# A change to a kernel

A Trainium2 kernel in Tile. Each change is traced through the code before it is run; then its result is given, and at the end why.

## The inputs

From the reference program:

~~~python
D_MODEL = 1024
BATCH = 1
SEQ = 256
DEPTH = 2
HEAD_DIM = 64
MOBA_HEADS = D_MODEL // (2 * HEAD_DIM)
MOBA_BLOCK = 256
MOBA_TOPK = 3
NSA_HEADS = D_MODEL // (2 * HEAD_DIM)
NSA_KV_GROUPS = 2
NSA_HEADS_PER_GROUP = NSA_HEADS // NSA_KV_GROUPS
NSA_CMP_BLOCK = 32
NSA_CMP_STRIDE = 16
NSA_CMP_HIDDEN = 256
NSA_SLC_BLOCK = 64
NSA_TOPN = 16
NSA_WINDOW = 512
NSA_FORCE_SCORE = 1e6
FOX_HEADS = D_MODEL // HEAD_DIM
D_FF = 4 * D_MODEL
REL_BUCKETS = 32
REL_MAX_DISTANCE = 1024
QUERY_BLOCK = 128
SEQ_ALIGN = MOBA_BLOCK
RMS_EPS = 1e-5
NEG_INF = -1e30
MOBA_W = MOBA_HEADS * HEAD_DIM
NSA_W = NSA_HEADS * HEAD_DIM
NSA_KV_W = NSA_KV_GROUPS * HEAD_DIM
EVEN_SPLITS = (MOBA_W, MOBA_W, MOBA_W, NSA_W) + (NSA_KV_W,) * 6 + (3 * NSA_HEADS,)
EVEN_IN = sum(EVEN_SPLITS)
FOX_W = FOX_HEADS * HEAD_DIM
ODD_SPLITS = (FOX_W, FOX_W, FOX_W, FOX_HEADS)
ODD_IN = sum(ODD_SPLITS)
N_BIAS_HEADS = MOBA_HEADS + NSA_HEADS
DEPTH_2 = 1
D_MIX = D_MODEL
D_POOL = D_MIX // 2
Q_BLOCK = 128
def setup_inputs(seed=0):
    out = dict(first_inputs(seed))
    for name, value in second_inputs(seed + 1).items():
        if name != "x":
            out[name + "_2"] = value
    return out
def setup_inputs(seed=0):
    import zlib
    import numpy as np
    out = dict(_drawn_inputs(seed))
    spreads = {}
    factors = {'mix_norm': 5.207,
     'cmp_pos_k': 8.0,
     'final_norm': 2.842,
     'b_ada_2': 2.908,
     'g_ffn1_2': 7.293,
     'g_mix_2': 4.866,
     'pool_scale_2': 6.509,
     'g_ffn2_2': 7.564}
    for name, (base, spread) in spreads.items():
        noise = np.random.default_rng([zlib.crc32(name.encode()), seed]).standard_normal(out[name].shape)
        drawn = base * np.exp(spread * noise) if base else spread * noise
        out[name] = jnp.asarray(drawn.astype(out[name].dtype))
    for name, factor in factors.items():
        out[name] = (out[name] * factor).astype(out[name].dtype)
    return out
~~~

## The kernel

This version passes the check below. Parts that the changes do not touch are left out, as marked.

~~~python
import math
from collections import deque
from contextlib import ExitStack
import numpy as np
import concourse.bass as bass
import concourse.tile as tile
from concourse import mybir
from concourse._compat import with_exitstack
F32 = mybir.dt.float32
F32R = mybir.dt.float32r
AF = mybir.ActivationFunctionType
OP = mybir.AluOpType
AX = mybir.AxisListType
PSUM = bass.MemoryType.PSUM
DRAM = bass.MemoryType.DRAM
P = 128
S = 256
D = 1024
KT = 8
# ... lines 20 to 34 left out
def _constants():
# ... lines 36 to 39 left out
    mult = ((d <= 128).astype(np.int64) + (d % 4 == 0) + (d % 16 == 0)) * (d >= 0)
# ... lines 41 to 51 left out
    mk = np.zeros((16, 384))
    for j in range(384):
# ... lines 54 to 56 left out
        else:
            mk[:, j] = BIG
    return np.ascontiguousarray(c128), oh.astype(np.float32), mk.astype(np.float32)
@with_exitstack
def tile_two_blocks(ctx, tc, a, out):
    nc = tc.nc
    pe, act, dve, sp, gp_ = nc.tensor, nc.scalar, nc.vector, nc.sync, nc.gpsimd
    since = {}
    def begin():
        since["last"] = nc.cur_bb.bb.instructions[-1]
    def end():
        code = nc.cur_bb.bb.instructions
        start = next(n for n in reversed(range(len(code))) if code[n] is since["last"])
        engines = [x.engine for x in (pe, act, dve, gp_)]
# ... lines 71 to 79 left out
    pool = ctx.enter_context(tc.tile_pool(name="sb", bufs=1))
    psum = ctx.enter_context(tc.tile_pool(name="ps", bufs=1, space=PSUM))
    dram = ctx.enter_context(tc.tile_pool(name="dr", bufs=1, space=DRAM))
    sizes = {}
    tc.sizes = sizes
    def sb(shape, dt=F32, tag=None, bufs=1):
        sizes[tag] = max(sizes.get(tag, 0), bufs * 4 * int(np.prod(shape[1:])))
        return pool.tile(shape, dt, name=tag, tag=tag, bufs=bufs)
    spare = deque(range(8))
    owner = {}
    def bank(name):
        b = spare.popleft()
        t = psum.tile([P, 512], F32, name=name, tag=f"b{b}", bufs=1)
        owner[id(t)] = (b, t)
        return t
    def drop(t):
        spare.append(owner.pop(id(t))[0])
    def rows(ap, t0, n):
        return ap[t0 * P:(t0 + n) * P, :].rearrange("(t p) c -> p t c", p=P)
    specs = []
    def spec(name, parts, kt, cols, direct=False):
        specs.append((name, parts, kt, cols, direct))
    we, wo = a["even_w_in"], a["even_w_out"]
    def cols_of(w, c0, n, t0=0, kt=KT):
        return rows(w, t0, kt)[:, :, c0:c0 + n]
    def spec_cols(name, w, c0, n=256, t0=0, kt=KT):
        spec(name, [(0, cols_of(w, c0, n, t0, kt))], kt, n)
    def spec_out(name, w, order):
        for g in (order[:4], order[4:]):
            for h in range(2):
                spec(name, [(0, rows(w, g[x], 2)[:, :, h * 512:h * 512 + 512], x) for x in (0, 2)], 4, 512)
    def blocks_of(n):
        return [(b, min(8, n - b)) for b in range(0, n, 8)]
    def spec_ffn(tag, first, w2, n):
        bl = blocks_of(n)
        for i in range(len(bl) + 1):
            if i < len(bl):
                first(*bl[i])
            if i >= 1:
                b, m = bl[i - 1]
                for c in range(4):
                    spec_cols(tag + "2", w2, c * 256, 256, b, m)
    def spec_mlp(layer):
        def first(b, m):
            for c in range(b * P, (b + m) * P, 256):
                spec_cols(f"mlp{layer}1", a["mlp_w1"][layer], c)
        spec_ffn(f"mlp{layer}", first, a["mlp_w2"][layer], 32)
    def spec_swi(i):
        def first(b, m):
            for t in range(b, b + m):
                spec(f"swi{i}1", [(0, cols_of(a[f"w{i}_gate_2"], t * P, P)),
                                  (P, cols_of(a[f"w{i}_up_2"], t * P, P))], KT, 256)
        spec_ffn(f"swi{i}", first, a[f"w{i}_down_2"], 22)
    spec_cols("nq", we, 1536)
    spec("kslwn", [(0, cols_of(we, 2304, P)), (P, cols_of(we, 2560, P))], KT, 256)
    for t in (0, 4):
        spec("vslwn", [(0, cols_of(we, 2432, P, t, 4)), (P, cols_of(we, 2688, 152, t, 4))], 4, 280)
# ... lines 137 to 147 stand in the diff
    for c in (3, 2, 1, 0):
        if c == 3:
            for t in (0, 4):
                spec_cols("fv", wf, 2048 + 256 * c, 272, t, 4)
        else:
            spec_cols("fv", wf, 2048 + 256 * c)
        spec_cols("fq", wf, 256 * c)
        spec_cols("fk", wf, 1024 + 256 * c)
    spec_out("fout", a["odd_w_out"], ODD)
# ... lines 157 to 169 stand in the diff
    state = {"next": 0, "loaded": 0}
    todo = deque()
    lows = deque()
    running = []
    def queue(dst, src):
        if "load" in state:
            with tc.issue_after(state["load"]):
                state["load"] = sp.dma_start(dst, src).ins
        else:
            state["load"] = sp.dma_start(dst, src).ins
    def load(i):
        if i >= len(specs):
            return
        name, parts, kt, cols, direct = specs[i]
        t = sb([P, 2048], F32, "raw", RAW)
        v = t[:, :kt * cols].rearrange("p (t c) -> p t c", t=kt)
        cut = [0, 2, 4, 6, kt] if i == 0 else [0, kt]
        for k0, k1 in zip(cut, cut[1:]):
            if k0:
                load_x(k0 // 2)
            for c0, src, *at in parts:
                if at:
                    queue(v[:, at[0]:at[0] + 2, c0:c0 + src.shape[2]], src)
                else:
                    queue(v[:, k0:k1, c0:c0 + src.shape[2]], src[:, k0:k1, :])
        raws[i] = v
    free = set()
    cap = [len(specs)]
    def load_to(limit):
        while state["loaded"] < min(limit + 1, len(specs), cap[0]):
            i = state["loaded"]
            if i >= RAW and i - RAW not in free:
                return
            load(i)
            state["loaded"] += 1
    def release(i):
        free.add(i)
        load_to(len(specs))
    halves = [(i, h) for i, x in enumerate(specs) if not x[4] for h in range(2)]
    unit = {x: u for u, x in enumerate(halves)}
    def conv(u):
        if u >= len(halves):
            return
        i, h = halves[u]
        name, parts, kt, cols, direct = specs[i]
        n = kt // 2
        def ordered(f):
# ... lines 217 to 224 left out
        def high():
# ... lines 226 to 228 left out
            if i:
                state["conva"] = act.activation(his[u], r[0], AF.Copy).ins
        def low():
# ... lines 232 to 235 left out
            else:
                for k in range(0, n, 2):
                    for j in range(h * n + k, h * n + k + 2):
                        split(j, gain["mix0"])
                    state["conva"] = act.activation(his[u][:, k:k + 2], r[0][:, k:k + 2], AF.Copy).ins
# ... lines 241 to 269 left out
    def take(name):
        i = next(x for x in range(len(specs)) if x not in taken and specs[x][0] == name)
        assert all(x in taken or specs[x][4] != specs[i][4] for x in range(i)), name
        taken.add(i)
# ... lines 274 to 282 left out
    def go(g, at=1):
# ... lines 284 to 297 left out
    def later(n, f):
        hooks.append([n, f])
    def poke():
        clock["t"] += 1
        for x in hooks:
            x[0] -= 1
        for x in [x for x in hooks if x[0] <= 0]:
            hooks.remove(x)
            x[1]()
        steps()
        if not state.get("hold"):
            if lows and (not todo or todo[0][0] > lows[0][0]):
                lows.popleft()[1]()
            if todo and halves[todo[0][0]][0] in raws:
                todo.popleft()[1]()
        ada["n"] += 1
        if ada["g"] is not None and ada["on"] and ada["n"] % 3 == 0:
            if not step(ada["g"]):
                ada["g"] = None
    opened = {}
    def push(key, g, at=1):
        opened[key] = opened.get(key, 0) + 1
        def f():
            yield from g
            opened[key] -= 1
        if at is None:
            quads.append(f())
        else:
            go(f(), at)
# ... lines 327 to 337 left out
        pe.matmul(ps, wh, xh, start=start, stop=False, **kw)
        pe.matmul(ps, wh, xl, start=False, stop=False, **kw)
# ... lines 340 to 359 left out
    act.activation(warm, ones[:, 0:1], AF.Copy)
# ... lines 361 to 368 left out
    oh = sb([32, 384], F32, "ev", 3)
    nc.gpsimd.dma_start(oh, a["onehot"])
    mk = sb([16, 384], F32, "ev", 3)
    nc.gpsimd.dma_start(mk, a["maskrow"])
# ... lines 373 to 385 left out
    def late_loads():
        for h in range(2):
            gp_.dma_start(w2k[:, :, 64 * h:64 * h + 64], rows(a["cmp_k_w2"], 0, 2))
        gp_.dma_start(w2v, rows(a["cmp_v_w2"], 0, 2))
    modT = sb([P, 72], F32, "modT")
    def ada_gen():
        cb = sb([P, D], F32, "cb")
        with tc.issue_after(state["load"]):
            sp.dma_start(cb, bass.AP(tensor=a["c_2"].tensor, offset=a["c_2"].offset, ap=[[0, P], [1, D]]))
        act.activation(cb, cb, AF.Silu)
        tiles = {}
# ... lines 397 to 403 left out
        yield
        ld(1)
        yield
        for i in range(72):
# ... lines 408 to 412 left out
            yield
        dve.tensor_tensor(modT, modT, bada, OP.add)
# ... lines 415 to 418 left out
    def split(j, g):
        h, l = cur["h"], cur["l"]
        sa = act.activation(h[:, j, :S], Ht[:, j, :], AF.Copy, scale=g[:, j:j + 1]).ins
# ... lines 422 to 424 left out
    def accumulate(name, t, sq, split_last=False):
        if t == 0:
            acc = sb([P, S], F32, "nv" if name == "ssb" else name)
            cur[name] = [acc]
            gp_.tensor_tensor(acc, sq[:, :S], sq[:, S:], OP.add)
        elif t < 3 or not split_last:
            acc = cur[name][0]
            for j in range(2):
                gp_.tensor_tensor(acc, acc, sq[:, j * S:(j + 1) * S], OP.add)
        else:
            cur[name] += [sq[:, :S], sq[:, S:]]
    def squares(t, fn=None, split_last=False):
# ... lines 437 to 440 left out
        if fn is not None:
            sq = sb([P, 512], F32, "ev", 3)
            for j in range(2):
                act.activation(sq[:, j * S:(j + 1) * S], Ht[:, 2 * t + j, :], AF.Square,
                               scale=fn[:, 2 * t + j:2 * t + j + 1])
            accumulate("ssb", t, sq)
    def first_squares(t):
# ... lines 448 to 453 left out
        if t % 2:
            eng = (gp_, dve)[t // 2]
            acc = sb([P, S], F32, ("ssq", "nv")[t // 2])
            eng.tensor_tensor(acc, sq[:, 0, :], sq[:, 1, :], OP.add)
            for j in (2, 3):
                eng.tensor_tensor(acc, acc, sq[:, j, :], OP.add)
# ... lines 460 to 467 left out
    def mean_sq(ps, ssq, c0):
        for i, x in enumerate(ssq):
            for b in range(2):
                m = pe.matmul(ps[:, c0 + 2 * b:c0 + 2 * b + 2], x[:, b * P:(b + 1) * P], ones[:, 0:2],
                              start=i == 0 and b == 0 and c0 == 0, stop=i == len(ssq) - 1, skip_group_check=True)
        return m.ins
    def rsqrt(v, s, r):
        gp_.tensor_tensor(r, v, mhalf, OP.pow)
        gp_.tensor_tensor(s, r, r, OP.mult)
        gp_.tensor_tensor(s, s, v, OP.mult)
        gp_.tensor_scalar(s, s, -0.5, 1.5, op0=OP.mult, op1=OP.add)
        gp_.tensor_tensor(r, s, r, OP.mult)
    def diag(r):
        dg = sb([P, 2, 2, P], F32R, "sq")
        for b in range(2):
            act.activation(dg[:, 0, b, :], ident, AF.Copy, scale=r[:, b:b + 1])
# ... lines 484 to 486 left out
    def spread(dg, dst):
        ps = bank("r")
        for i in range(2):
            pe.matmul(ps[:, :S], ones_r, dg[:, i].rearrange("p b c -> p (b c)"), start=i == 0, stop=i == 1)
        act.activation(dst, ps[:, :S], AF.Copy)
        drop(ps)
    norm = {"pending": None}
    def stage(*steps):
# ... lines 495 to 504 left out
        for n, f in steps:
            later(n, ordered(f))
        later(steps[-1][0], last)
# ... lines 508 to 512 left out
    def norm_begin(eps, n1=N1, n2=N2):
        n = sb([P, 4, 2], F32, "nat", 2)
        dg = []
        def f1():
            ps = bank("ss")
            mean_sq(ps, cur["ssq"], 0)
            dve.tensor_scalar(n[:, 0], ps[:, 0:4:2], 1.0 / D, eps, op0=OP.mult, op1=OP.add)
# ... lines 520 to 528 left out
    def rb2(p0=0, p1=P):
        return cur["r"][p0:p1, None, :S].to_broadcast([p1 - p0, 2, S])
    def two(ps, p0=0, p1=P):
        return ps[p0:p1, :512].rearrange("p (t s) -> p t s", t=2)
    def gemm_t(name, ps_of, m=P, n=S, shared=False, chunk=4):
# ... lines 534 to 537 left out
        for h in range(2):
            ks = w.half(h)
            for k0 in ks[::chunk]:
                for j in range(nt):
# ... lines 542 to 545 left out
                    if k0 + chunk == ks[-1] + 1:
                        poke()
    def gemm_pair(name, m=P, chunk=4):
        ps = bank("g")
        gemm_t(name, lambda j: ps[:, j * S:(j + 1) * S], m, shared=True, chunk=chunk)
        return ps
    def gemm_nat_more(name):
# ... lines 553 to 555 left out
        for k0 in (0, 4):
            w = take(name)
            for h in range(2):
# ... lines 559 to 564 left out
                poke()
        return pss
    def gemm_nat(name):
        ps = bank("g")
# ... lines 569 to 571 left out
        for h in range(2):
            ks = w.half(h)
            for b in range(2):
# ... lines 575 to 579 left out
                poke()
# ... lines 581 to 584 left out
    def evac_v(ps, v):
        for b in range(2):
            act.activation(v[:, b, :], ps[b][:, :S] if isinstance(ps, list) else ps[:, b * S:(b + 1) * S], AF.Copy,
                           scale=cur["nat"][:, b:b + 1])
        if not isinstance(ps, list):
            drop(ps)
    def evac_q(ps, q):
        dve.scalar_tensor_tensor(q, two(ps), -0.125, rb2(), op0=OP.mult, op1=OP.mult)
        drop(ps)
    def evac_k(ps, k):
        dve.tensor_tensor(k, two(ps), rb2(), OP.mult)
        drop(ps)
    class Out:
# ... lines 598 to 604 left out
        def high(self):
            act.activation(self.oh[:, self.idx:self.idx + 2, :], two(self.ps), AF.Copy)
# ... lines 607 to 611 left out
    def quad(q, k_of, v_of, bias_of, gate_of, o, last, pre=None, quick=False):
        while len(spare) < 4 + room["n"]:
            yield 1
        t, ps = {}, {}
# ... lines 616 to 618 left out
                    t[j, e] = sb([P, 384], F32, "sb", 6)
# ... lines 620 to 630 left out
        for j in range(2):
            for e in range(2):
                if pre is None:
                    t[j, e] = sb([P, 384], F32, "sb", 6)
# ... lines 635 to 637 left out
                dve.tensor_tensor_reduce(x[:, 0:P], p[:, 0:P], b0, 1.0, 3.0e38, OP.add, OP.min, mn[:, 0:1])
                dve.tensor_tensor_reduce(x[:, P:384], p[:, P:384], b1, 1.0, 3.0e38, OP.add, OP.min, mn[:, 1:2])
                act.activation(x[:, 0:P], x[:, 0:P], AF.Exp, scale=-1.0, bias=mn[:, 0:1],
                               accum_out=rr[j][:, 2 * e:2 * e + 1])
                act.activation(x[:, P:384], x[:, P:384], AF.Exp, scale=-1.0, bias=mn[:, 1:2],
                               accum_out=rr[j][:, 2 * e + 1:2 * e + 2])
                drop(p)
            yield 1 if j == 0 or quick else 2
        def scale(j):
# ... lines 647 to 655 left out
        def turn(j, e):
# ... lines 657 to 660 left out
            act.activation(pt[j, e], p[:, :384], AF.Copy)
            drop(p)
        scale(0)
        yield 1
        for j in range(2):
            for e in range(2):
                while len(spare) < 1 + room["n"]:
                    yield 1
                turn(j, e)
                if j == 0 and e == 0:
                    scale(1)
                if not quick or e == 0 and j == 0:
                    yield 1
        yield 1
        while o.ps is None and len(spare) < 1 + room["n"]:
            yield 1
        ps = o.get()
# ... lines 678 to 687 left out
        if last:
            o.high()
            if not quick:
                yield 1
            o.low()
    def out_proj(name, oh, ol, order, needs, done):
        acc = [None] * 4
        def part(c, g):
# ... lines 696 to 711 left out
            if c == 0:
                for h in range(2):
                    settle(needs[2 * g + h])
                    w.half(h)
                    for jj in range(4):
                        product(jj, h)
                        if jj % 2:
                            poke()
# ... lines 720 to 722 left out
            for jj in range(4):
# ... lines 724 to 729 left out
                poke()
# ... lines 731 to 735 left out
    def add_h(j, ps):
        dve.tensor_tensor(Ht[:, j, :], Ht[:, j, :], ps, OP.add)
    def ffn(tag, n, up, done, hold=True):
# ... lines 739 to 741 left out
        for i in range(len(bl) + 1):
            if i < len(bl):
                hh = sb([P, 8, S], F32R, "hh", 2)
                hl = sb([P, 8, S], F32R, "hl", 2)
                hid[i] = (hh, hl)
                up(bl[i][1], hh, hl)
# ... lines 748 to 750 left out
            hh, hl = hid.pop(b)
            m = bl[b][1]
            for t in range(4):
# ... lines 754 to 760 left out
                def part(jj, ks):
                    s = slice(jj * P, (jj + 1) * P)
                    for k in ks:
                        mm3(half(jj), w.h(k, s), w.l(k, s), hh[:, k, :], hl[:, k, :],
                            b == 0 and t < 2 and k == 0, end and k == m - 1, skip_group_check=True)
                    poke()
# ... lines 767 to 786 left out
    def mlp(layer, nextfeed):
# ... lines 788 to 793 left out
        def up(m, hh, hl):
            for c in range(m // 2):
                ps = gemm_pair(f"mlp{layer}1")
                t = sb([P, 512], F32, "ev", 3)
# ... lines 798 to 800 left out
                o = hh[:, 2 * c:2 * c + 2, :].rearrange("p t s -> p (t s)")
                act.activation(o, t, AF.Copy)
                dve.tensor_tensor(hl[:, 2 * c:2 * c + 2, :].rearrange("p t s -> p (t s)"), t, o.bitcast(F32),
                                  OP.subtract)
        def done(j, ps):
# ... lines 806 to 808 left out
            u = sb([P, S], F32, "ev", 3)
            dve.tensor_tensor(u, ps, r2["r"][:, :S], OP.mult)
            dve.tensor_tensor(Ht[:, j, :], Ht[:, j, :], u, OP.add)
# ... lines 812 to 815 left out
    def lagged(g, add):
        wait = []
        def low():
            j = wait.pop()
            h, l = cur["h"], cur["l"]
            sd = dve.scalar_tensor_tensor(l[:, j, :S], Ht[:, j, :], g[:, j:j + 1], h[:, j, :S].bitcast(F32),
                                          op0=OP.mult, op1=OP.subtract).ins
            if j % 2:
                squares(j // 2)
            return sd
        def done(j, ps):
            add(j, ps)
            h = cur["h"]
            if wait:
                low()
            sa = act.activation(h[:, j, :S], Ht[:, j, :], AF.Copy, scale=g[:, j:j + 1]).ins
            wait.append(j)
            if j == KT - 1:
                state.update(hold=False, splita=sa, splitd=low())
        return done
    def feeder(g, fn=None, sh=None):
        def f(t):
            if t is None:
                new_n()
                if sh is not None:
                    h, l = cur["h"], cur["l"]
                    act.activation(h[:, :, 256], sh, AF.Copy)
                    dve.tensor_tensor(l[:, :, 256], sh, h[:, :, 256].bitcast(F32), OP.subtract)
                    dve.memset(h[:, :, 257].bitcast(F32), 0.0)
                    dve.memset(l[:, :, 257].bitcast(F32), 0.0)
            else:
                feed(t, g, fn)
        return f
    def body():
        new_n()
        for u in range(WB - 1):
            conv(u)
        for t in range(4):
            if t < 2:
                force(t)
            first_squares(t)
        norm_begin(1e-5)
        oh_ = sb([P, KT, 258], F32R, "nh", 2)[:, :, :S]
        ol_ = sb([P, KT, 258], F32R, "nl", 2)[:, :, :S]
        T = [sb([P, 8, S], F32, "hh", 2) for _ in range(2)]
        onsa = sb([P, 4, S], F32, "ada", 2)
        pcs = sb([P, 2, P], F32, "pcs")
# ... lines 863 to 889 stand in the diff
        BL = qb[:, 1024:1984].rearrange("p (n c g m) -> p n c g m", n=2, c=16, g=2)
        kd_ = sb([P, 2, 2, S], F32, "ada", 2)
        kd = [kd_[:, 0], kd_[:, 1]]
        nv = sb([P, 2, S], F32, "nv")
        gates = sb([P, 2, 24], F32, "gates")
        ps_q = gemm_pair("nq", chunk=2)
        begin()
        on_norm(lambda: evac_q(ps_q, nq[:, 0]))
        ps_k = gemm_pair("kslwn")
        def put_k():
            for g in range(2):
                for h in range(2):
                    dve.tensor_tensor(kd[g][64 * h:64 * h + 64], two(ps_k, 64 * g, 64 * g + 64),
                                      rb2(64 * g, 64 * g + 64), OP.mult)
            drop(ps_k)
        on_norm(put_k)
        ps_v = gemm_nat_more("vslwn")
        def put_v():
            evac_v(ps_v, nv)
            for b in range(2):
                dve.tensor_scalar(gates[:, b, :], ps_v[b][:, S:280], cur["nat"][:, b:b + 1], None, op0=OP.mult)
                drop(ps_v[b])
            act.activation(gates, gates, AF.Exp, scale=-1.0)
            dve.tensor_scalar(gates, gates, 1.0, None, op0=OP.add)
            dve.reciprocal(gates, gates)
            g = gates[:, 0, :].rearrange("p (h c) -> p h c", c=3)[:, :, 0]
            dve.tensor_tensor(g, g, valid.to_broadcast([P, 8]), OP.mult)
        on_norm(put_v)
        class Partial(Out):
            def high(self):
                act.activation(onsa[:, self.idx:self.idx + 2, :], two(self.ps), AF.Copy)
            def low(self):
                drop(self.ps)
        def nsa(c, br, o):
            return quad(
                nq[:, c], lambda j, e: kd[c][64 * e:64 * e + 64, br, :],
                lambda j, e, b: nv[:, b, 128 * br + 64 * c:128 * br + 64 * c + 64],
                lambda j, e: (T[1][:, 4 * c + 2 * j + e, P:S], T[1][:, 4 * c + 2 * j + e, :]),
                lambda j: gates.rearrange("p b (h c) -> p h b c", c=3)[:, 4 * c + 2 * j:4 * c + 2 * j + 2, :, 1 + br],
                o, br == 1)
        def push_n(c):
            o = Partial(None, None, 2 * c)
            for br in range(2):
                push(("n", c), nsa(c, br, o), None)
# ... lines 934 to 939 stand in the diff
        for g in range(2):
            s = slice(64 * g, 64 * g + 64)
            rbs = r[s, None, :S].to_broadcast([64, 2, S])
            dve.tensor_tensor(X[0:64, g, :, :], two(ps_c, 64 * g, 64 * g + 64), rbs, OP.mult)
            dve.tensor_tensor(X[64:128, g, :, 0:S - 1],
                              two(ps_c, 64 * g, 64 * g + 64)[:, :, 1:S],
                              r[s, None, 1:S].to_broadcast([64, 2, S - 1]), OP.mult)
        drop(ps_c)
        for n, pos in ((0, posk), (1, posv)):
            for g in range(2):
                x = X[:, g, n, :].rearrange("p (n c) -> p c n", c=16)
                gp_.tensor_tensor(BL[:, n, 0:8, g, :], x[:, 0:16:2, 0:15],
                                  pos[:, 0:8, None].to_broadcast([P, 8, 15]), OP.add)
                gp_.tensor_tensor(BL[:, n, 8:16, g, :], x[:, 0:16:2, 1:16],
                                  pos[:, 8:16, None].to_broadcast([P, 8, 15]), OP.add)
        zb = sb([P, 1024], F32, "cb")
        hT = zb[:, 0:512].rearrange("p (g h c) -> p g h c", g=2, h=2)
        vrep = [zb[:, 512 + 256 * g:768 + 256 * g].rearrange("p (q d) -> p q d", q=4) for g in range(2)]
        gp_.memset(zb, 0.0)
        gp_.tensor_copy(Cb[:, :, 0, 0:7], T[1][:, :, 159:256:16])
        gp_.tensor_copy(Cb[:, :, 1, :], T[1][:, :, 31:256:16])
        def compress(n):
            ps = bank("c")
            for half in range(2):
                wt = take("cmp")
                w = wt.raw
                for c in range(8):
                    cc = 8 * half + c
# ... lines 968 to 974 stand in the diff
            dve.memset(t, 0.0)
            for jq in range(4):
                act.activation(t[32 * jq:32 * jq + 30, :], ps[32 * jq:32 * jq + 30, :S], AF.Copy)
            drop(ps)
            return t
        def silu_sum(t):
            p = bank("a")
            for h in range(2):
                pe.matmul(p[:, 32 * h:32 * h + 30], t[:, h * P:(h + 1) * P], sel[:, 0:30], start=True, stop=True)
            e = sb([P, 2, 30], F32, "se", 2)
            src = p[:, 0:64].rearrange("p (h c) -> p h c", h=2)[:, :, 0:30]
            act.activation(e, src, AF.Exp, scale=-1.0)
            dve.tensor_scalar(e, e, 1.0, None, op0=OP.add)
            dve.reciprocal(e, e)
            return p, src, e
        kcT = sb([P, 30], F32, "kcT")
        def space(n):
            return len(spare) >= n + room["n"]
        def cmp_k(t):
            while not space(1):
                yield 1
            p, src, e = silu_sum(t)
            hk = sb([P, 2, 30], F32, "hk")
            dve.tensor_tensor(hk, src, e, OP.mult)
            drop(p)
            yield 2
            while not space(1):
                yield 1
            p = bank("a")
            for h in range(2):
                pe.matmul(p[:, 0:30], w2k[:, h, :], hk[:, h, :], start=h == 0, stop=h == 1)
            dve.tensor_copy(kcT, p[:, 0:30])
            drop(p)
        def cmp_v(t):
            while not space(1):
                yield 1
            p, src, e = silu_sum(t)
            for g in range(2):
                for q in range(4):
                    dve.tensor_tensor(hT[:, g, :, 32 * q:32 * q + 15], src[:, :, 15 * g:15 * g + 15],
                                      e[:, :, 15 * g:15 * g + 15], OP.mult)
            drop(p)
            yield 2
            while not space(1):
                yield 1
            p = bank("a")
            for g in range(2):
# ... lines 1022 to 1028 left out
        def cmp_unit(c, q):
            while not space(2):
                yield 1
# ... lines 1032 to 1040 left out
            for e in range(2):
                src = ps[e][:, :64].rearrange("p (j b n) -> p j b n", j=2, b=2)[:, :, :, 0:15]
                bias = Cb[:, 4 * c + e:4 * c + e + 3:2, :, :]
                dve.tensor_tensor(t[:, e, :, :, :], src, bias, OP.add)
                drop(ps[e])
            t8 = t.rearrange("p e j b n -> p (e j b) n")
            st = sb([P, 3, 8], F32, "cst8", 2)
            dve.tensor_reduce(st[:, 0, :], t8, AX.X, OP.min)
            dve.tensor_tensor(t8, t8, st[:, 0, :, None].to_broadcast([P, 8, 15]), OP.subtract)
            act.activation(t8, t8, AF.Exp, scale=-1.0)
            yield 2
            dve.tensor_reduce(st[:, 1, :], t8, AX.X, OP.add)
            dve.reciprocal(st[:, 2, :], st[:, 1, :])
            for e in range(2):
                for j in range(2):
                    h = 4 * c + 2 * j + e
                    o = 4 * e + 2 * j
                    dve.tensor_tensor(st[:, 2, o:o + 2], st[:, 2, o:o + 2], gates[:, :, 3 * h], OP.mult)
            for e in range(2):
                for j in range(2):
                    hl = 2 * j + e
                    o = 4 * e + 2 * j
                    dve.tensor_tensor(pcs[:, :, 32 * hl:32 * hl + 15], t8[:, o:o + 2, :],
                                      st[:, 2, o:o + 2, None].to_broadcast([P, 2, 15]), OP.mult)
            yield 2
            while not space(1):
                yield 1
            p = bank("a")
            for b in range(2):
                pe.transpose(p[:, b * P:(b + 1) * P], pcs[:, b, :], ident)
            pt = sb([P, S], F32, "ptc", 2)
            act.activation(pt, p[:, :S], AF.Copy)
            drop(p)
            over.add(c)
            yield 2
            while opened["n", c] or not space(1):
                yield 1
            p = bank("a")
            for j in range(2):
                for e in range(2):
                    pe.matmul(p[64 * e:64 * e + 64, j * S:(j + 1) * S], vrep[c][:, 2 * j + e, :], pt, start=j == 0,
                              stop=True, skip_group_check=True)
            o = onsa[:, 2 * c:2 * c + 2, :]
            i = 4 + 2 * c
            dve.tensor_tensor(o, o, two(p), OP.add)
            drop(p)
            act.activation(oh_[:, i:i + 2, :], o, AF.Copy)
            yield 1
            dve.tensor_tensor(ol_[:, i:i + 2, :], o, oh_[:, i:i + 2, :].bitcast(F32), OP.subtract)
# ... lines 1090 to 1104 stand in the diff
                lambda j, e: (T[0][:, 4 * c + 2 * j + e, P:S], T[0][:, 4 * c + 2 * j + e, :]),
                None, Out(oh_, ol_, 2 * c), True, quick=c == 1), None)
        over = set()
        def unit_of(c):
            while opened["c"] or c and 0 not in over:
                yield 1
            yield from cmp_unit(c, nq[:, c])
        for c in range(2):
            moba(c)
        new_n()
        out_proj("eout", oh_, ol_, EVEN, [("o", 0), ("u", 0), ("u", 1), ("o", 1)], lagged(gain["mlp0"], add_h))
        end()
        with tc.issue_after(state["load"]):
            sp.dma_start(cst[:, 128:896], a["c128"][:, 128:896])
            b = a["odd_b_forget"]
            sp.dma_start(bfor, bass.AP(tensor=b.tensor, offset=b.offset, ap=[[0, P], [1, 16]]))
        ada["g"] = ada_gen()
        mlp(0, feeder(gain["mix1"]))
        begin()
        norm_begin(1e-5, 2, 5)
        cumb = [sb([P, 8, S], F32, "hh", 2) for _ in range(2)]
        tri = cmask[:, P:S]
        def forget(ps):
            t = sb([P, 4, 2, 16], F32, "ev", 3)
            lf = [t[:, x] for x in range(4)]
            for b in range(2):
                dve.scalar_tensor_tensor(lf[0][:, b], ps[b][:, S:272], cur["nat"][:, b:b + 1], bfor,
                                         op0=OP.mult, op1=OP.add)
            dve.scalar_tensor_tensor(lf[1], lf[0], -1.0, lf[0], op0=OP.mult, op1=OP.max)
            act.activation(lf[2], lf[1], AF.Exp, scale=-1.0)
            act.activation(lf[2], lf[2], AF.Ln, bias=1.0)
            dve.scalar_tensor_tensor(lf[3], lf[0], 0.0, lf[2], op0=OP.min, op1=OP.subtract)
            for b in range(2):
                drop(ps[b])
            yield 3
            while len(spare) < 2:
                yield 1
            p = bank("a")
            for b in range(2):
                pe.transpose(p[:16, b * P:(b + 1) * P], lf[3][:, b], ident)
            cs = sb([16, 2, S], F32, "ev", 3)
            dve.memset(cs[:, 1], 1.0)
            dve.tensor_tensor_scan(cs[:, 0], cs[:, 1], p[:16, :S], 0.0, OP.mult, OP.add)
            drop(p)
            cd = dram.tile([16, S], F32, name="cd")
            gp_.dma_start(cd, cs[:, 0])
            for x in (3, 2, 1, 0):
                gp_.dma_start(cumb[x // 2][:, 4 * (x % 2):4 * (x % 2) + 4],
                              bass.AP(tensor=cd.tensor, offset=cd.offset + 4 * S * x, ap=[[0, P], [S, 4], [1, S]]))
            mask(3)
        def mask(x):
            part = cumb[x // 2][:, 4 * (x % 2):4 * (x % 2) + 4, P:S]
            gp_.tensor_tensor(part, part, tri[:, None, :].to_broadcast([P, 4, P]), OP.add)
        oh_ = sb([P, KT, 258], F32R, "nh", 2)[:, :, :S]
        ol_ = sb([P, KT, 258], F32R, "nl", 2)[:, :, :S]
        for c in (3, 2, 1, 0):
            first = c == 3
            if first:
# ... lines 1163 to 1167 left out
                later(1, put_v)
                ps_q = gemm_pair("fq")
                on_norm(lambda: evac_q(ps_q, q))
            else:
# ... lines 1172 to 1175 left out
                evac_q(gemm_pair("fq"), q)
                mask(c)
            evac_k(gemm_pair("fk"), k)
            bts = {}
            def pre(j, e, t, c=c, bts=bts):
                h = 4 * c + 2 * j + e
                gp_.tensor_tensor(t[:, 0:P], cumb[h // 8][:, h % 8, 0:P], tri, OP.add)
                bts[j, e] = (t[:, 0:P], cumb[h // 8][:, h % 8, :])
            def attend(c=c, q=q, k=k, v=v, bts=bts, pre=pre):
                push(("f", c), quad(
# ... lines 1186 to 1189 left out
            if first:
                later(5, attend)
# ... lines 1192 to 1199 left out
        def modulation():
# ... lines 1201 to 1203 left out
            for i, n in enumerate(("ffn1", "mix2", "ffn2")):
                dve.scalar_tensor_tensor(gp[:, i, :], modT[:, 24 * i + 8:24 * i + 16], 1.0, gain[n],
                                         op0=OP.add, op1=OP.mult)
# ... lines 1207 to 1218 left out
        def first_norm1():
# ... lines 1220 to 1223 left out
            dve.tensor_scalar(n[:, 0], ps[:, 0:4:2], 1.0 / D, 1e-5, op0=OP.mult, op1=OP.add)
# ... lines 1225 to 1228 left out
            dve.tensor_scalar(n[:, 3], n[:, 3], 1e-6, None, op0=OP.add)
            rsqrt(n[:, 3], n[:, 4], n[:, 5])
            gp_.tensor_tensor(n[:, 6], n[:, 5], n[:, 2], OP.mult)
# ... lines 1232 to 1238 left out
        def first_norm5():
            u = sb([P, S], F32, "ssq")
            spread(dgs[1], u)
            def rescale():
                for j in range(KT):
                    dve.scalar_tensor_tensor(Ht[:, j, :], Ht[:, j, :], gain["final"][:, j:j + 1], u[:, :S],
                                             op0=OP.mult, op1=OP.mult)
                    yield
            go(rescale())
        def first_stage():
            stage((N1, first_norm1), (N2 + 1, first_norm2), (N2 + 2, first_norm3))
            later(N2 + 4, first_norm4)
            later(N2 + 5, first_norm5)
        def swiglu(i, norm, nextfeed):
            m = i - 1
            gi = 0 if i == 1 else 2
            norm()
            def up(mt, hh, hl):
                for c in range(mt):
                    pss = [bank("g"), bank("g")]
                    gemm_t(f"swi{i}1", lambda j: pss[j][:, :258], n=258)
                    on_norm(lambda c=c, pss=pss: evac(c, pss, hh, hl))
            def evac(c, pss, hh, hl):
                r = cur["r"][:, :S]
                bb = sb([P, 2], F32, "bb", 3)
                t = sb([P, 512], F32, "ev", 3)
                for e in range(2):
                    dve.tensor_copy(bb[:, e:e + 1], pss[e][:, 256:257])
                    dve.tensor_tensor(t[:, e * S:(e + 1) * S], pss[e][:, :S], r, OP.mult)
                    drop(pss[e])
                    if e == 0:
                        act.activation(t[:, :S], t[:, :S], AF.Silu, bias=bb[:, 0:1])
                dve.scalar_tensor_tensor(t[:, :S], t[:, S:], bb[:, 1:2], t[:, :S], op0=OP.add, op1=OP.mult)
                act.activation(hh[:, c, :], t[:, :S], AF.Copy)
                dve.tensor_tensor(hl[:, c, :], t[:, :S], hh[:, c, :].bitcast(F32), OP.subtract)
            def done(j, ps):
                if j == 0:
                    nextfeed(None)
                dve.scalar_tensor_tensor(Ht[:, j, :], ps, gt[:, gi, j:j + 1], Ht[:, j, :], op0=OP.mult, op1=OP.add)
                nextfeed(j)
            ffn(f"swi{i}", 22, up, done, i == 1)
        swiglu(1, lambda: first_stage(), feeder(gp[:, 1, :], None, shv[1]))
        oh_ = sb([P, KT, 258], F32R, "nh", 2)[:, :, :S]
        ol_ = sb([P, KT, 258], F32R, "nl", 2)[:, :, :S]
        wpool = sb([P, 4, P], F32, "ada", 2)
        sp.dma_start(wpool, a["w_pool_2"].rearrange("g c d -> c g d"))
        Db = sb([P, 8, S], F32, "hh", 2)
        for h in range(8):
            dve.scalar_tensor_tensor(Db[:, h, :], dist, 2.0 ** -(h + 1), pen, op0=OP.mult, op1=OP.add)
        begin()
        room["n"] = 2
        norm_begin(1e-6)
        def proj(name, put):
            pss = {}
            def of(j):
                pss[j] = bank("g")
                return pss[j][:, :258]
            gemm_t(name, of, n=258)
            for j in range(2):
# ... lines 1298 to 1307 stand in the diff
            pad = 1
            for s in range(gi + 1):
                d = 1 << s
                t = sb([P, 272], F32, "sb", 6)
                dve.tensor_tensor(t[:, pad:], src[:, pad:], src[:, pad - d:272 - d], OP.add)
                src = t
                pad += 2 * d
            pl = sb([P, S], F32, "sb", 6)
# ... lines 1316 to 1322 stand in the diff
            pe.matmul(ps[:, :S], wpool[:, gi, :], pl, start=True, stop=True)
            act.activation(oh_[:, gi, :], ps[:, :S], AF.Copy, scale=pscale[:, gi:gi + 1])
# ... lines 1325 to 1337 stand in the diff
                yield 1
            p = bank("a")
            for b in range(2):
# ... lines 1341 to 1349 stand in the diff
                affine(vt, ps)
                go(v_trans(vt, v, j), 3)
            proj("hv", put_v)
            proj("hq", lambda j, ps: affine(q[:, j, :], ps, -0.125))
            proj("hk", lambda j, ps: affine(k[:, j, :], ps))
            def attend(c=c, q=q, k=k, v=v):
                push(("h", c), quad(
                    q, lambda j, e: k[64 * e:64 * e + 64, j, :],
                    lambda j, e, b: v[:, b, 128 * j + 64 * e:128 * j + 64 * e + 64],
                    lambda j, e: (Db[:, 4 * c + 2 * j + e, P:S], Db[:, 4 * c + 2 * j + e, :]),
                    None, Out(oh_, ol_, 4 + 2 * c), True, quick=c == 1), None)
            on_norm(lambda attend=attend: later(2, attend))
        f = feeder(gp[:, 2, :], None, shv[2])
        def add2(j, ps):
            dve.scalar_tensor_tensor(Ht[:, j, :], ps, gt[:, 1, j:j + 1], Ht[:, j, :], op0=OP.mult, op1=OP.add)
        f(None)
        out_proj("hout", oh_, ol_, range(8), ["pool", "pool", ("h", 0), ("h", 1)], lagged(gp[:, 2, :], add2))
        end()
        Hg = sb([P, KT, 258], F32, "nh", 2)[:, :, :S]
        def last(j):
            if j is None:
                return
            if j >= 6:
                sq = sb([P, S], F32, "sq6" if j == 6 else "sq")
                with tc.high_priority():
                    act.activation(sq, Ht[:, j, :], AF.Square)
                cur["ssq"].append(sq)
            elif j % 2:
                squares(j // 2)
            dve.tensor_scalar(Hg[:, j, :], Ht[:, j, :], gain["out"][:, j:j + 1], None, op0=OP.mult)
        swiglu(2, lambda: norm_begin(1e-6), last)
        banks = [[bank("t") for h in range(2)] for b in range(2)]
        def transposes(js, after):
            with tc.issue_after(after):
                for j in js:
                    for b in range(2):
                        t = pe.transpose(banks[b][j // 4][:, j % 4 * P:(j % 4 + 1) * P], Hg[:, j, b * P:(b + 1) * P],
                                         ident).ins
            return t
        ps = bank("ss")
        t = transposes(range(6), state["mm"])
        with tc.issue_after(t):
            m = mean_sq(ps, cur["ssq"], 0)
        transposes((6, 7), m)
        n = sb([P, 4, 2], F32, "nat", 2)
        v, s, r = n[:, 0], n[:, 1], n[:, 2]
        dve.tensor_scalar(v, ps[:, 0:4:2], 1.0 / D, 1e-6, op0=OP.mult, op1=OP.add)
        gp_.tensor_tensor(r, v, mhalf, OP.pow)
        dve.tensor_tensor(s, r, r, OP.mult)
        dve.scalar_tensor_tensor(s, s, -0.5, v, op0=OP.mult, op1=OP.mult)
        dve.scalar_tensor_tensor(r, s, 1.5, r, op0=OP.add, op1=OP.mult)
        o = [sb([P, D], F32, "ada", 2) for b in range(2)]
        for b, c0, m in ((0, 0, 256), (0, 256, 256), (1, 0, 512)):
            for h in range(2):
                part = o[b][:, 512 * h + c0:512 * h + c0 + m]
                if h:
                    act.activation(part, banks[b][h][:, c0:c0 + m], AF.Copy, scale=r[:, b:b + 1])
                else:
                    dve.tensor_scalar(part, banks[b][h][:, c0:c0 + m], r[:, b:b + 1], None, op0=OP.mult)
                (act if h else sp).dma_start(out[b * P:(b + 1) * P, 512 * h + c0:512 * h + c0 + m], part)
    body()
_DIRECT = ["even_w_in", "even_w_out", "cmp_k_w1", "cmp_k_w2", "cmp_v_w1", "cmp_v_w2", "odd_w_in", "odd_w_out",
# ... lines 1412 to 1446 left out
~~~

## The check

Each version is built for the chip and then run in the instruction-level simulator with its race detector on. The run must end, and the outputs must be finite and agree with the reference within bounds. A version can fail by a data race, a semaphore race, a deadlock, NaN or inf, wrong values, a read of memory that it has not written, or a refusal by the build. The simulator fills memory that was never written with NaN and refuses most reads of bytes that still belong to an earlier tile. Tile gives a tile its slot at its first write; tiles of one tag take their slots in the order in which the code first writes them, while other ready work may be reordered; a deadlock over slots is found when the kernel is built.

## Change 1, to the kernel above

~~~diff
--- before.py
+++ after.py
@@ -137,11 +137,13 @@
     spec_cols("nq", we, 1792)
     spec_cols("kcvc", we, 2048)
     for c in range(2):
-        for n, c0, w in (("mq", 0, None), ("mv", 1024, "cmp_k_w1"), ("mk", 512, "cmp_v_w1")):
-            spec_cols(n, we, c0 + 256 * c)
-            if w and c == 0:
+        spec_cols("mv", we, 1024 + 256 * c)
+        spec_cols("mq", we, 256 * c)
+        if c == 0:
+            for w in ("cmp_k_w1", "cmp_v_w1"):
                 for h in range(2):
                     spec("cmp", [(0, rows(a[w], 8 * h, 8))], 8, 256, True)
+        spec_cols("mk", we, 512 + 256 * c)
     spec_out("eout", wo, EVEN)
     spec_mlp(0)
     wf = a["odd_w_in"]
@@ -157,13 +159,12 @@
     spec_mlp(1)
     spec_swi(1)
     wh2 = a["w_in_2"]
+    for d in range(2):
+        spec_cols("hu", wh2, 256 * d)
     for c in range(2):
         spec_cols("hv", wh2, 1536 + 256 * c)
         spec_cols("hq", wh2, 512 + 256 * c)
         spec_cols("hk", wh2, 1024 + 256 * c)
-        if c == 0:
-            for d in range(2):
-                spec_cols("hu", wh2, 256 * d)
     spec_out("hout", a["w_out_2"], range(8))
     spec_swi(2)
     raws, his, los = {}, {}, {}
@@ -863,27 +864,21 @@
         Cb = sb([P, 8, 2, 15], F32, "Cb")
         gp_.memset(pcs, 0.0)
         gp_.memset(Cb, BIG)
-        vd = [dram.tile([32, 8, 384], F32, name=f"vd{x}") for x in range(2)]
-        def write_table(x):
-            gp_.dma_start(vd[x].rearrange("a h j -> h a j"),
-                          vexp[8 * x:8 * x + 8, None, :].to_broadcast([8, 32, 384]))
+        vd = dram.tile([32, 16, 384], F32, name="vd")
         def read_table(x):
             for b in range(4):
                 gp_.dma_start(T[x].rearrange("(a b) h f -> b a h f", b=4)[b],
-                              bass.AP(tensor=vd[x].tensor, offset=vd[x].offset + 127 - b,
-                                      ap=[[3072 - 4, 32], [384, 8], [1, S]]))
-        vexp = sb([16, 384], F32, "ev", 3)
+                      bass.AP(tensor=vd.tensor, offset=vd.offset + 127 - b + 384 * 8 * x,
+                              ap=[[6144 - 4, 32], [384, 8], [1, S]]))
         def bias_tables():
             ps = bank("b")
             with tc.issue_after(state["mm"]):
                 pe.matmul(ps[:16, :384], relb, oh, start=True, stop=True)
+            vexp = sb([16, 384], F32, "ev", 3)
             dve.tensor_tensor(vexp, ps[:16, :384], mk, OP.add)
             drop(ps)
-            write_table(1)
+            gp_.dma_start(vd.rearrange("a h j -> h a j"), vexp[:, None, :].to_broadcast([16, 32, 384]))
             later(6, lambda: read_table(1))
-            later(12, lambda: write_table(0))
-            later(16, late_loads)
-            later(18, lambda: read_table(0))
         later(2, bias_tables)
         qb = sb([P, 2048], F32, "hl", 2)
         nq = qb[:, 0:1024].rearrange("p (c t s) -> p c t s", c=2, t=2)
@@ -934,6 +929,8 @@
         later(2, lambda: push_n(0))
         evac_q(gemm_pair("nq"), nq[:, 1])
         push_n(1)
+        late_loads()
+        read_table(0)
         ps_c = gemm_pair("kcvc")
         X = sb([P, 1024], F32, "cb").rearrange("p (g n s) -> p g n s", g=2, n=2)
         r = cur["r"]
@@ -968,7 +965,7 @@
                     jq = cc % 4
                     pe.matmul(ps[32 * jq:32 * jq + 30, 0:S], BL[:, n, cc, :, :], w[:, c, :], start=cc < 4, stop=cc >= 12)
                 release(wt.i)
-            poke()
+                poke()
             return gather(ps)
         def gather(ps):
             t = sb([P, S], F32, "ptc", 2)
@@ -1090,15 +1087,14 @@
         t = sb([P, 4, 2, S], F32, "hl", 2)
         q, k, v = t[:, 0], t[:, 1], (t[:, 2], t[:, 3])
         def moba(c):
-            evac_q(gemm_pair("mq"), q)
             evac_v(gemm_nat("mv"), v[c])
             if c == 0:
                 push("c", cmp_k(compress(0)), 2)
-            evac_k(gemm_pair("mk"), k)
-            if c == 0:
                 push("c", cmp_v(compress(1)), 3)
                 for x in range(2):
                     push(("u", x), unit_of(x))
+            evac_q(gemm_pair("mq"), q)
+            evac_k(gemm_pair("mk"), k)
             push(("o", c), quad(
                 q, lambda j, e: k[64 * e:64 * e + 64, j, :],
                 lambda j, e, b: v[c][:, b, 128 * j + 64 * e:128 * j + 64 * e + 64],
@@ -1298,10 +1294,10 @@
                 on_norm(lambda j=j: put(j, pss[j]))
         def affine(dst, ps, sc=1.0):
             bb = sb([P, 2], F32, "bb", 3)
-            dve.tensor_scalar(bb[:, 0:1], ps[:, 256:257], sc, None, op0=OP.mult)
+            act.activation(bb[:, 0:1], ps[:, 256:257], AF.Copy, scale=sc)
             dve.scalar_tensor_tensor(dst, ps[:, :S], sc, cur["r"][:, :S], op0=OP.mult, op1=OP.mult)
             drop(ps)
-            dve.tensor_scalar(dst, dst, bb[:, 0:1], None, op0=OP.add)
+            act.activation(dst, dst, AF.Identity, bias=bb[:, 0:1])
         def pool_gen(gi, u):
             w = 2 << gi
             src = u
@@ -1316,7 +1312,7 @@
             dve.scalar_tensor_tensor(pl, src[:, 16:], 1.0 / w, u[:, 16:], op0=OP.mult, op1=OP.subtract)
             dve.tensor_tensor(pl[:, 0:16], src[:, 16:32], cinv[:, 16 * gi:16 * gi + 16], OP.mult)
             dve.tensor_tensor(pl[:, 0:16], pl[:, 0:16], u[:, 16:32], OP.subtract)
-            yield 4
+            yield 2
             while not space(1):
                 yield 1
             ps = bank("a")
@@ -1325,13 +1321,14 @@
             dve.scalar_tensor_tensor(ol_[:, gi, :], ps[:, :S], pscale[:, gi:gi + 1], oh_[:, gi, :].bitcast(F32),
                                      op0=OP.mult, op1=OP.subtract)
             drop(ps)
+        us = sb([P, 4, 272], F32, "hh", 2)
         def hu():
             for c in range(2):
                 def put(j, ps, c=c):
-                    u = sb([P, 272], F32, "ev", 3)
+                    u = us[:, 2 * c + j]
                     dve.memset(u[:, 0:16], 0.0)
                     affine(u[:, 16:], ps)
-                    push("pool", pool_gen(2 * c + j, u))
+                    push("pool", pool_gen(2 * c + j, u), 1 + 3 * c + 2 * j)
                 proj("hu", put)
         def v_trans(vt, v, j):
             while not space(1):
@@ -1341,9 +1338,8 @@
                 pe.transpose(p[:, b * P:(b + 1) * P], vt[:, b * P:(b + 1) * P], ident)
             act.activation(v[:, :, j * P:(j + 1) * P], p[:, :S].rearrange("p (b c) -> p b c", b=2), AF.Copy)
             drop(p)
+        hu()
         for c in range(2):
-            if c == 1:
-                hu()
             q, k, v = qkv()
             def put_v(j, ps, v=v):
                 vt = sb([P, S], F32, "ev", 3)
~~~

### Trace

1. The diff, hunk by hunk.
 - Specs, first layer: the `c == 0` order becomes mv, mq, four direct `cmp`, mk, and for `c == 1` it is mv, mq, mk. This touches the `raw` ring and the conversion units.
 - Specs, second layer: both `hu` move ahead of hv, hq, hk.
 - Bias tables: one DRAM tile `vd` [32,16,384] replaces two of [32,8,384]. There is one write, and `vexp` (tag `ev`) is created inside `bias_tables`.
 - `late_loads()` and `read_table(0)` become direct calls after `push_n(1)`.
 - `compress`: `poke()` runs once per half.
 - `moba`: v first, then both compressions, then q and k.
 - `affine`: two DVE operations move to ACT, on `bb`, PSUM and `dst`.
 - `pool_gen`: `yield 4` becomes `yield 2`.
 - `us` [P,4,272] in tag `hh` replaces four `ev` tiles, and the pushes get start delays.
 - `hu()` is called before the loop.

2. Spec order against `take`. The assertion wants all earlier specs of the same directness taken. Non-direct calls now run `gemm_nat("mv")`, `gemm_pair("mq")`, `gemm_pair("mk")` per c, matching mv, mq, mk. Direct calls are `compress(0)` twice and `compress(1)` twice, matching cmp_k_w1 halves 0 and 1, then cmp_v_w1 halves 0 and 1. In the second layer the calls are hu, hu, then hv, hq, hk twice, matching the list. The assertion holds everywhere.

3. Can the `raw` ring stall, since the cmp tiles are taken while mq is not? With mv at index i, mq is i+1, cmp are i+2 to i+5 and mk is i+6. The last cmp needs `i + 5 - RAW in free`. For RAW of 5 that is mv, already consumed; for a larger RAW it is older still. For RAW of 4 it is mq, which must be converted first. `poke` pops one conversion when its raw is present, and there are pokes in `gemm_nat` and now one after each cmp half. The values of RAW and WB are left out, so this stays a small residue. Nothing printed shows a stall.

4. Table addresses. `vd` has strides 6144 (16·384), 384 and 1. The read starts at `127 - b + 384 * 8 * x` with `[6144 - 4, 32], [384, 8], [1, S]`. For partition p = 4a+b the column is 127 − b − 4a + f = 127 − p + f. At p = 0 the columns are 127 to 382, at p = 64 they are 63 to 318, and at p = 127 they are 0 to 255. All lie within 384. For x = 1 the head offset is 3072, so heads 8 to 15 are read; for x = 0, heads 0 to 7. The write destination `h a j` has shape [16,32,384], equal to the broadcast source. Partition comes from dim 0 on both sides. The write is 16·32 = 512 runs of 1536 bytes. Addresses and shapes are sound.

5. Is `vd` written before `read_table(0)` is emitted? `bias_tables` is at poke 2 and `read_table(1)` at poke 8. `gemm_pair` pokes at the end of each half for each j, which makes 4; nq gives 4, kslwn 4, vslwn 2 or more, and the second nq 4. About 14 or more have passed when `read_table(0)` is reached. The write at poke 2 precedes it, and `read_table(1)` precedes the T[1] copies as before. The same tensor handle orders write and read. T[0] is now filled before any `moba` quad names it.

6. `vexp` in `ev`: its slot comes at the first write, the `dve.tensor_tensor`, which stands at the same point. Its last reader is now the single write at poke 2, so its life shortens. `late_loads` writes w2k and w2v before `cmp_k` and `cmp_v` exist. Both close.

7. Does `moba(1)` overwrite q or k before the quad of `("o", 0)` has read them? `t` is one tile, and q and k are shared by both c. Formerly, after the push came mq (4 pokes) and then `evac_q`, while k was overwritten after mq, mv and mk, which is 12 pokes. Now after the push come mv (4) and mq (4), so q is overwritten after 8, and k after mk, at 12. The margin for q doubles and for k is equal.
 Counted from `push_n(1)`, the old push was at 4+4+4+1+4+1 = 18 and q fell at 22. The new push is at 4+4+2+2+4+4 = 20 and q falls at 28, with k at 32 instead of 30. The quads queued ahead therefore get more pokes before either deadline. The cmp generators start earlier and compete for banks, which could delay a quad start. The stepper is left out, but the deadlines moved later, by 6 pokes for q and 2 for k.

8. `compress` with a poke between halves. Generators run while bank "c" holds an open accumulation. They use other banks, since `bank` pops from `spare` and this one stays owned. The `start=cc < 4` flags act once on each of four quadrants; the PSUM page of the Trainium skill states that the clear covers the bank and the quadrants written, so another bank's start cannot disturb it. `cmp_k` may begin inside `compress(1)`. It reads the first `ptc` tile, fully gathered, while the second gather takes the second of two slots. The following `pt` waits for `opened["c"]` through `unit_of`, so both readers of `ptc` are already emitted.

9. `unit_of` and `over` are set before `for c in range(2): moba(c)`. `opened["c"]` becomes non-zero when `cmp_v` is pushed, before the units are pushed. The first write of `t` is now v[0], in the same `hl` slot. `cur["nat"]` was already used by `put_v`.

10. `affine` on ACT. `bb` is `Copy` of a PSUM column with an immediate scale, fp32 in and SBUF out: legal. DVE then reads the same bank, and Tile orders same-bank pairs of two engines within one tile. Both reads come before `drop(ps)`. The last operation is `Identity` with a [P,1] fp32 bias, in place with identical addresses. The value is ps·sc·r + bb, as before. Is Identity in the active table? The ScalarE page of the Trainium skill says identity stands in every set, so a wrong-set result is excluded.

11. `us` in `hh`. A row of 4·272·4 = 4352 bytes fits the 8192-byte slot. After swiglu 1's three blocks the slots go hh1 s0, hh2 s1, hh3 s0, Db s1, us s0. hh3's last readers are swiglu 1's down products, emitted earlier, so no cycle arises. swiglu 2 then takes Db's and us's slots, whose readers are settled by the `"pool"` and `("h", c)` needs of `out_proj`.
 Index 2c+j runs 0 to 3. Columns 0 to 15 get the memset and 16 to 271 get `affine`, so all 272 are written before `pool_gen` reads them.

12. Pool timing. If all puts fire together, the starts are 1, 3, 4 and 6, with products at 3, 5, 6 and 8. About two `pl` tiles overlap in six `sb` slots, and each chain releases its `t` tiles as it goes. `space(1)` leaves `room` banks for `proj`. Pending `hu` projections hold the same two banks each as hv and hq did. `hu()` needs `pool_gen`, `space` and `proj`, all defined above it.

13. Weighing. No fault was established. The riskiest new accesses are the merged `vd` reads, closed by `ap=[[6144 - 4, 32], [384, 8], [1, S]]` with the offset sum of step 4, and the reuse of q, closed by the longer gap of step 7. The residue is the unseen `RAW` and the stepper. The forecast is that it passes.

Verdict before the run: it passes the check (chance of passing: 82 in 100).

### Result

The version passed the check. It also gave the right result on a Trainium2 chip.

## Why change 1 passed

A near version deadlocked:

~~~text
DeadlockException: Deadlock detected!
Tile raw_10221 (needed by I-10222, InstDMACopy from kernel.py::178) is waiting for a slot of tag 'raw' (without tag= or offset=, a tile's tag is its name) of pool 'sb' (bufs=5); all of that tag's slots are held by raw_10004, raw_10050, raw_10119, raw_9851, raw_9908.
Tile ev_10179 (needed by I-10180, InstMemset from kernel.py::1328) is waiting for a slot of tag 'ev' (without tag= or offset=, a tile's tag is its name) of pool 'sb' (bufs=3); all of that tag's slots are held by ev_10161, ev_10167, ev_10173.
If the tiles on a line above must be live at the same time, raise bufs= for their tag or give some of them another tag.
[cut]
~~~

From that version to this one:

~~~diff
--- before.py
+++ after.py
@@ -1322,8 +1322,9 @@
                                      op0=OP.mult, op1=OP.subtract)
             drop(ps)
+        us = sb([P, 4, 272], F32, "hh", 2)
         def hu():
             for c in range(2):
                 def put(j, ps, c=c):
-                    u = sb([P, 272], F32, "ev", 3)
+                    u = us[:, 2 * c + j]
                     dve.memset(u[:, 0:16], 0.0)
                     affine(u[:, 16:], ps)
~~~

It could most easily have broken where `hu()` moved directly behind `norm_begin(1e-6)`. `proj` hands each `put` to `on_norm`, so the four puts likely run together once the norm is ready, while the pushes start only after 1, 3, 4 and 6 pokes. Four inputs are then live before `pool_gen` has read the first.

The near version took each input from tag `ev`, with 3 slots. Its message has an `InstMemset`, `ev_10179`, waiting while `ev_10161`, `ev_10167` and `ev_10173` hold every slot: line 1328 of that version is the memset of `u`, and the four names stand an even 6 numbers apart, so it is the fourth `u` behind the first three. The waiting `raw` tile likely stands behind the same block. Their releases need `pool_gen` reads emitted after that memset. Likely `begin()`/`end()` hold each engine to emission order, so those DVE reads cannot pass it; that body is left out. The rule, from the message: tiles live at the same time need enough slots in their tag.

Here `us = sb([P, 4, 272], F32, "hh", 2)` gives all four inputs one tile: 4352 bytes in an 8192-byte slot, with `u = us[:, 2 * c + j]` disjoint. The older kernel kept `u` in `ev`, but called `hu()` at `c == 1`, likely after the norm, with pokes between the two projections.

The trace in hindsight. One detail of step 9 is false: `opened["c"]` becomes non-zero already when `cmp_k` is pushed, ahead of `cmp_v`, which does not change its conclusion. Step 11 decided it: `us` fits an `hh` slot and waits only on earlier work. Step 12 raised "If all puts fire together", yet nothing tied this to the 3 `ev` slots, so the reason for `us` stayed unnamed. Step 3 left `RAW` open; the near message prints `bufs=5` for `raw`, and with 5 the last cmp needs only mv freed. Its doubt about a stall, and step 7's about quads delayed past the reuse of q and k, are settled by the pass for this version. Steps 3, 7 and 12 leaned on left-out code (the values of `RAW` and `WB`, the stepper, `on_norm`).

To carry over. When a projection moves ahead of a pending norm, count the tiles its deferred callbacks write before the first delayed consumer is emitted, and compare that with the tag's slots.
